# A change to a kernel

A Trainium2 kernel in Tile. Each change is traced through the code before it is run; then its result is given, and at the end why.

## The inputs

From the reference program:

~~~python
D_MODEL = 1024
BATCH = 1
SEQ = 256
DEPTH = 2
POOL_WINDOWS = (2, 4, 8, 16)
N_POOL_GROUPS = len(POOL_WINDOWS)
POOL_WIDTH = D_MODEL // 2
POOL_GROUP = POOL_WIDTH // N_POOL_GROUPS
RET_HEADS = 4
RET_QK_DIM = 64
RET_V_DIM = 128
RET_WIDTH = RET_HEADS * RET_V_DIM
RET_CHUNK = 128
ROPE_BASE = 10000.0
AB_SPLITS = (POOL_WIDTH,
             POOL_WIDTH + RET_HEADS * RET_QK_DIM,
             POOL_WIDTH + 2 * RET_HEADS * RET_QK_DIM,
             POOL_WIDTH + 2 * RET_HEADS * RET_QK_DIM + RET_WIDTH)
AB_IN = POOL_WIDTH + 2 * RET_HEADS * RET_QK_DIM + 2 * RET_WIDTH
AB_OUT_IN = POOL_WIDTH + RET_WIDTH
HGRN_HEADS = 8
HGRN_EXPAND = 128
HGRN_FDIM = HGRN_HEADS * HGRN_EXPAND
HGRN_V_DIM = D_MODEL // HGRN_HEADS
HGRN_CHUNK = 32
C_SPLITS = (HGRN_FDIM, 2 * HGRN_FDIM, 2 * HGRN_FDIM + D_MODEL)
C_IN = 2 * HGRN_FDIM + 2 * D_MODEL
PEER_HEADS = 8
PEER_NKEYS = 128
PEER_EXPERTS = PEER_NKEYS * PEER_NKEYS
PEER_KEY_DIM = 256
PEER_HALF = PEER_KEY_DIM // 2
def setup_inputs(seed=0):
    out = dict(first_inputs(seed))
    for name, value in second_inputs(seed + 1).items():
        if name != "x":
            out[name + "_2"] = value
    return out
def setup_inputs(seed=0):
    import zlib
    import numpy as np
    out = dict(_drawn_inputs(seed))
    spreads = {}
    factors = {'pool_scale': 3.537,
     'ret_norm_g': 3.624,
     'hgrn_norm_g': 4.124,
     'rw_w2_2': 64.0,
     'rw_a0_2': 10.189,
     'rw_k_k_2': 55.206,
     'rw_gn_b_2': 35.241,
     'mla_g_qa_2': 6.234,
     'mla_g_kva_2': 4.417,
     'g_ple_2': 85.418,
     'rw_a2_2': 2.828,
     'rw_k_a_2': 5.958,
     'rw_gn_w_2': 6.972,
     'g_ffn_2': 3.335}
    for name, (base, spread) in spreads.items():
        noise = np.random.default_rng([zlib.crc32(name.encode()), seed]).standard_normal(out[name].shape)
        drawn = base * np.exp(spread * noise) if base else spread * noise
        out[name] = jnp.asarray(drawn.astype(out[name].dtype))
    for name, factor in factors.items():
        out[name] = (out[name] * factor).astype(out[name].dtype)
    return out
~~~

## The kernel

This version passes the check below. Parts that the changes do not touch are left out, as marked.

~~~python
import math
import numpy as np
from contextlib import ExitStack
import concourse.bass as bass
import concourse.bacc as bacc
import concourse.tile as tile
from concourse import mybir
from concourse.bass_utils import run_bass_kernel_spmd
import concourse._compat as _compat
def _quiet(msg, *args, **kwargs):
    pass
_compat.warn_once_per_call_stack = _quiet
# ... lines 13 to 22 left out
PSUM = bass.MemoryType.PSUM
T, D = 256, 1024
# ... lines 25 to 28 left out
class Kern:
    def __init__(self, tc, ctx):
        self.tc, self.nc, self.ctx = tc, tc.nc, ctx
        nc = self.nc
        self.const = ctx.enter_context(tc.tile_pool(name="const", bufs=1))
        self.pers = ctx.enter_context(tc.tile_pool(name="pers", bufs=1))
        self.strm = ctx.enter_context(tc.tile_pool(name="strm", bufs=1))
        self.dram = ctx.enter_context(tc.tile_pool(name="hdram", bufs=1, space=bass.MemoryType.DRAM))
        self.ps = ctx.enter_context(tc.tile_pool(name="ps", bufs=1, space=PSUM))
        c = self.const
# ... lines 39 to 54 left out
        self.eps["pi/2"] = t
    stop = None
    def start(self, I):
        nc = self.nc
        self.lnc = self.const.tile([128, 4, 2, 8], F32, name="lnc")
# ... lines 60 to 65 stand in the diff
        for i in range(4):
            self.put(x, 2 * i, 2, raw[:, i * 512:i * 512 + 512])
        return x
    def bank(self, tag, dt=F32, n=512):
        return self.ps.tile([128, n], dt, name="ps_" + tag, tag=tag, bufs={"a": 4, "b": 2, "c": 2}[tag])
    def load(self, src, n=2048):
        raw = self.strm.tile([128, 2048], F32, name="raw", tag="raw", bufs=2)[:, :n]
        self.nc.sync.dma_start(raw, src)
        return raw
    def split(self, raw, lo="v"):
        n = raw.shape[-1]
        hi = self.strm.tile([128, 1024], F32R, name="whi", tag="whi", bufs=4)[:, :n]
        low = self.strm.tile([128, 1024], F32R, name="wlo", tag="wlo", bufs=4)[:, :n]
        self.nc.scalar.copy(hi, raw)
        eng = self.nc.vector if lo == "v" else self.nc.gpsimd
        eng.tensor_tensor(low, raw, hi.bitcast(F32), op=ALU.subtract)
        return hi, low
    def mm3(self, out, whi, wlo, xhi, xlo, start, stop):
        mm = self.nc.tensor.matmul
        mm(out, whi, xhi, start=start, stop=False, skip_group_check=True)
        mm(out, whi, xlo, start=False, stop=False, skip_group_check=True)
        mm(out, wlo, xhi, start=False, stop=stop, skip_group_check=True)
    def fm(self, out, w, x):
        (whi, wlo), (xhi, xlo) = w, x
        for c in range(8):
            s = slice(c * 128, c * 128 + 128)
# ... lines 92 to 96 left out
    def put(self, dst, c, n, src, scale=None, tmp=None):
        nc = self.nc
        hi, lo = (d[:, c:c + n].rearrange("p c t -> p (c t)") for d in dst)
        if scale is not None:
            nc.scalar.activation(tmp, src, AF.Copy, scale=scale)
            src = tmp
        nc.scalar.copy(hi, src)
        nc.vector.tensor_tensor(lo, src, hi.bitcast(F32), op=ALU.subtract)
    def transposed(self, src, dst, c0=0, n=8):
        for c2 in range(0, n, 2):
# ... lines 107 to 113 left out
    def transposed_tb(self, half, src, dst, tb, g, b=None):
        nc = self.nc
        ts = slice(tb * 128, tb * 128 + 128)
# ... lines 117 to 147 left out
    def row(self, pool, src, n, name, tag=None, bufs=1):
# ... lines 149 to 151 left out
    def rstd(self, v, eps, scale=1.0):
        self.nc.scalar.activation(v, v, AF.Sqrt, bias=self.eps[eps], scale=scale)
        self.nc.vector.reciprocal(v, v)
    def rows(self, half, g, name):
# ... lines 156 to 164 left out
        for tb in range(2):
# ... lines 166 to 174 left out
    def store_h(self, tb, h, owed=None):
# ... lines 176 to 180 left out
    def scaled(self, dst, src, scale, bias=None):
# ... lines 182 to 189 left out
    def layernorm(self, half, h, acc, W, layer, k, then=None):
# ... lines 191 to 194 left out
        for tb in range(2):
# ... lines 196 to 230 left out
    def mixer_ab(self, x, W):
        nc = self.nc
        sub, add, mul = ALU.subtract, ALU.add, ALU.mult
        with ExitStack() as st:
            mx = st.enter_context(self.tc.tile_pool(name="mab", bufs=1))
# ... lines 236 to 252 left out
            R = []
            for n, nm in ((0, "qr"), (1, "kr")):
# ... lines 255 to 258 left out
                nc.vector.tensor_tensor(a, p, cos.unsqueeze(1).to_broadcast([128, 2, 256]), op=mul)
                nc.vector.tensor_tensor(b, p, sin.unsqueeze(1).to_broadcast([128, 2, 256]), op=mul)
                nc.vector.tensor_tensor(r[:, 0], a[:, 0], b[:, 1], op=sub)
                nc.vector.tensor_tensor(r[:, 1], a[:, 1], b[:, 0], op=add)
                R.append(r)
            qr, kr = R
            pv = [self.bank("a") for _ in range(2)]
            self.tm(pv, W["ab_tm"][0:2], x)
            v = mx.tile([128, 2, 512], F32, name="v")
            for tb in range(2):
                nc.scalar.copy(v[:, tb], pv[tb])
            pgt = [self.bank("a") for _ in range(2)]
            self.tm(pgt, W["ab_tm"][2:4], x)
            gs = mx.tile([128, 2, 512], F32, name="gs")
            for tb in range(2):
                nc.scalar.activation(gs[:, tb], pgt[tb], AF.Silu)
                nc.gpsimd.tensor_tensor(gs[:, tb], gs[:, tb], ng, op=mul)
            P0 = mx.tile([128, 4, 256], F32, name="P0")
# ... lines 277 to 287 stand in the diff
            for tb in range(2):
                po = self.bank("a")
                for h in range(4):
                    o, vs = po[:, h * 128:h * 128 + 128], slice(h * 128, h * 128 + 128)
# ... lines 292 to 296 left out
                for h in range(4):
                    nc.vector.bn_stats(s6[:, h], po[:, h * 128:h * 128 + 128])
                    nc.vector.bn_aggr(mv[:, h], s6[:, h])
                self.rstd(mv[:, :, 1], 1e-5)
                for h in range(4):
                    nc.vector.tensor_scalar(yb[:, tb, h * 128:h * 128 + 128], po[:, h * 128:h * 128 + 128],
# ... lines 303 to 307 left out
            for i in range(2):
                nc.scalar.copy(up[:, 2 * i:2 * i + 2, 16:272], pair(2 + i).rearrange("p (a t) -> p a t", a=2))
            sm = mx.tile([128, 2, 272], F32, name="sm")
            pp = mx.tile([128, 4, 256], F32, name="pp")
            for gi in range(4):
                src, lo, w = up[:, gi], 0, 1
                for k in range(gi + 1):
                    lo += w
                    dst = sm[:, k % 2]
                    nc.vector.tensor_tensor(dst[:, lo:272], src[:, lo:272], src[:, lo - w:272 - w], op=add)
                    src, w = dst, 2 * w
                nc.vector.tensor_tensor(pp[:, gi], src[:, 16:272], inv[:, gi], op=mul)
# ... lines 320 to 329 left out
    def mixer_c(self, x, W):
        nc = self.nc
        sub, add, mul = ALU.subtract, ALU.add, ALU.mult
        with ExitStack() as st:
            mx = st.enter_context(self.tc.tile_pool(name="mc", bufs=1))
# ... lines 335 to 354 left out
            P = mx.tile([128, 4, 4, 128], F32, name="P")
# ... lines 356 to 374 left out
            lf = big("lf")
            nc.scalar.activation(flat(lf), flat(f), AF.Ln)
# ... lines 377 to 379 left out
            nc.vector.tensor_tensor_scan(flat(b), keep.rearrange("p h c s -> p (h c s)"), flat(lf), 0.0,
# ... lines 381 to 384 left out
            nc.scalar.activation(dec.rearrange("p h c -> p (h c)").unsqueeze(2), last, AF.Exp)
            eb = big("lf")
            nc.vector.tensor_tensor(ch(eb), last.to_broadcast([128, 64, 32]), ch(b), op=sub)
            nc.scalar.activation(flat(eb), flat(eb), AF.Exp)
            ko = big("ko")
            nc.vector.tensor_tensor(flat(ko), flat(eb), flat(k), op=mul)
            en = big("lf")
            nc.scalar.activation(flat(en), flat(b), AF.Exp, scale=-1.0)
            ki = big("ki")
            nc.vector.tensor_tensor(flat(ki), flat(en), flat(k), op=mul)
            nc.scalar.activation(flat(b), flat(b), AF.Exp)
            qi = big("qi")
            for i in range(4):
# ... lines 398 to 419 stand in the diff
                        for h in range(4):
                            H = hh * 4 + h
                            nc.vector.scalar_tensor_tensor(Sn[:, H], S[c][:, H], dec[:, H, c:c + 1],
                                                           p[:, h * 128:h * 128 + 128], op0=mul, op1=add)
                S.append(Sn)
            for d in range(2):
                pv = [self.bank("a") for _ in range(2)]
                self.tm(pv, W["c_tm"][4 + 2 * d:6 + 2 * d], x)
                for tb in range(2):
                    s = slice(d * 512, d * 512 + 512)
                    nc.scalar.activation(gs[:, tb, s], pv[tb], AF.Silu)
                    nc.gpsimd.tensor_tensor(gs[:, tb, s], gs[:, tb, s], ng[:, s], op=mul)
            yb = mx.tile([128, 2, D], F32, name="yb")
            sq = mx.tile([128, 128], F32, name="sq", tag="sq", bufs=2)
            for tb in range(2):
                ss = mx.tile([128, 8], F32, name="ss", tag="ss", bufs=2)
                po = []
                for hh in range(2):
                    u = tb * 2 + hh
                    p = self.bank("c")
                    for h in range(4):
                        ts = slice(tb * 128, tb * 128 + 128)
                        nc.tensor.matmul(p[:, h * 128:h * 128 + 128], ki[:, hh * 4 + h, ts], qi[:, hh * 4 + h, ts],
                                         start=True, stop=True)
                    nc.vector.copy_predicated(P[:, u], blk.bitcast(U32).unsqueeze(1).to_broadcast([128, 4, 128]),
                                              p.rearrange("p (h t) -> p h t", h=4))
                    o = self.bank("a")
                    po.append(o)
                    for h in range(4):
                        H = hh * 4 + h
                        oh, hs = o[:, h * 128:h * 128 + 128], slice(H * 128, H * 128 + 128)
                        nc.tensor.matmul(oh, P[:, u, h], v[:, tb, hs], start=h == 0, stop=False, skip_group_check=True)
                    for h in range(4):
                        H = hh * 4 + h
                        for c in range(4):
                            C = tb * 4 + c
                            if C:
                                nc.tensor.matmul(o[c * 32:c * 32 + 32, h * 128:h * 128 + 128],
                                                 qi[:, H, C * 32:C * 32 + 32], S[C][:, H],
                                                 start=False, stop=h == 3, skip_group_check=True)
                    for h in range(4):
                        H = hh * 4 + h
# ... lines 462 to 464 left out
                for H in range(8):
                    hs = slice(H * 128, H * 128 + 128)
                    nc.vector.scalar_tensor_tensor(yb[:, tb, hs], po[H // 4][:, H % 4 * 128:H % 4 * 128 + 128],
                                                   ss[:, H:H + 1], gs[:, tb, hs], op0=mul, op1=mul)
            y = self.transposed(lambda tb, c: yb[:, tb, c * 128:c * 128 + 128], self.halves())
            half = lambda name: mx.tile([128, 512], F32, name=name, tag="S", bufs=7) if name != "h" else mx.tile(
                [128, 512], F32, name=name, tag="lnh", bufs=4)
            h = self.load_h(half, W)
            acc = [[self.bank("a") for _ in range(2)] for _ in range(2)]
            for d in range(2):
                self.tm([acc[0][d], acc[1][d]], W["c_out"][2 * d:2 * d + 2], y, outer=d == 1)
            return self.layernorm(half, h, acc, W, 1, 0)
    def block2(self, x, W):
        nc = self.nc
        sub, add, mul = ALU.subtract, ALU.add, ALU.mult
# ... lines 480 to 486 stand in the diff
                t = mx.tile(shape, dt, name=name)
                nc.scalar.dma_start(t, W[name])
                return t
            pm = [self.bank("a") for _ in range(2)]
            self.tm([p[:, :416] for p in pm], W["mla_tm"], x, w=416, outer=True)
            mu = const("rw_mu", [128, 15])
            cols = const("rw_cols", [128, 2 * 4 * 2 + 5 * 4])
# ... lines 494 to 501 stand in the diff
            nc.gpsimd.memset(ones, 0.0)
            for p in range(2):
                nc.gpsimd.memset(ones[64 * p:64 * p + 64, 64 * p:64 * p + 64], 1.0)
            keep = mx.tile([128, 8, 64], F16, name="keep")
            nc.gpsimd.memset(keep, 1.0)
            nc.gpsimd.memset(keep[:, :, 0:1], 0.0)
            def shifted(i, dst, n=2):
# ... lines 509 to 513 left out
                up, w = r3(gran("up")), r3(gran("sh"))
                nc.scalar.copy(up, r3(p))
# ... lines 516 to 518 left out
                for k in range(n):
                    c = 2 * i + k
                    nc.vector.scalar_tensor_tensor(dst[k], w[:, k], mu[:, c:c + 1], up[:, k], op0=mul, op1=add)
            slot = lambda name, tag: self.strm.tile([128, 1024], F32, name=name, tag=tag, bufs=4)
            flat2 = lambda t: t.rearrange("p a t -> p (a t)")
            gr = gran("mlag")
            nc.scalar.dma_start(gr[:, :384], bass.AP(tensor=W["mla_g"].tensor, offset=W["mla_g"].offset, ap=[[0, 128], [1, 384]]))
            rope = const("k_rope", [128, 2])
            cT = slot("cT", "whi")[:, :768].rearrange("p (c t) -> p c t", c=3)
            krT = [self.bank("c"), None]
            for tb in range(2):
                cn = gran("cn")
                s = self.strm.tile([128, 2], F32, name="rs", tag="rs", bufs=4)
                parts = (slice(0, 256), slice(256, 384))
                for i, ps in enumerate(parts):
                    nc.scalar.activation(cn[:, ps], pm[tb][:, ps], AF.Square, accum_out=s[:, i:i + 1])
                    self.rstd(s[:, i:i + 1], 1e-6, 1.0 / (256, 128)[i])
                    nc.vector.scalar_tensor_tensor(cn[:, ps], pm[tb][:, ps], s[:, i:i + 1], gr[:, ps], op0=mul, op1=mul)
                kr = pm[tb][:, 384:416].rearrange("p (a i) -> p a i", a=2)
# ... lines 538 to 545 left out
            cs = gran("cs").rearrange("p (a t) -> p a t", a=2)
# ... lines 547 to 566 left out
            lwa = mx.tile([128, 2, 256], F32, name="lwa")
# ... lines 568 to 570 left out
            def cut(i, dst):
# ... lines 572 to 574 left out
                for tb in range(2):
                    nc.scalar.copy(dst[tb][:, f:f + 2], w[:, :, tb * 128:tb * 128 + 128])
# ... lines 577 to 585 left out
            for tb in range(2):
# ... lines 587 to 589 left out
                q2 = gran("q2")
                nc.scalar.activation(q2, flat(kkT[tb]), AF.Square)
                p = self.bank("c")
                mm(p, ones, q2, start=True, stop=True)
                n2 = gran("n2")
# ... lines 595 to 598 left out
            Vt = []
            for tb in range(2):
# ... lines 601 to 603 left out
                t = gran("Vt")
                nc.scalar.copy(t, p)
                Vt.append(t)
            ksum, O = [None, None], [g4("O") for _ in range(2)]
            S = [None, None]
            PR = {}
            def prep(d, tb):
# ... lines 611 to 626 stand in the diff
                nc.vector.tensor_scalar(flat(lw), flat(lw), -math.exp(-0.5), None, op0=mul)
                yield
                b = g4("b")
                fb, fl = flat(b), flat(lw)
                if d:
                    fb, fl = fb[:, ::-1], fl[:, ::-1]
# ... lines 633 to 642 stand in the diff
                AR = mx.tile([128, 4, 2, 128], F32, name="AR", tag="AR", bufs=2)
                nc.vector.scalar_tensor_tensor(AR[:, :, 0], lw, -1.0, kkT[tb], op0=mul, op1=mul)
                nc.gpsimd.tensor_tensor(AR[:, :, 1], b, rT[tb], op=mul)
                yield
                bt, kt = g4("bt"), g4("kt")
                nc.gpsimd.tensor_tensor(flat(bt), flat(kkT[tb]), flat(a), op=mul)
                nc.gpsimd.tensor_tensor(flat(bt), flat(bt), flat(e3), op=mul)
# ... lines 650 to 652 left out
                if fresh:
                    ksum[tb] = g4("ksum")
                    kd = ksum[tb]
                else:
                    kd = a
                nc.vector.scalar_tensor_tensor(flat(kd), flat(a), 1.0, flat(kT[tb]), op0=add, op1=mul)
                nc.vector.tensor_tensor(flat(kt), flat(kd), flat(e3), op=mul)
                if not fresh:
# ... lines 661 to 667 stand in the diff
                        nc.tensor.transpose(p[:, f * 128:f * 128 + 128], src[:, f] if n else AR[:, f, 0], self.ident)
                    if n == 0:
# ... lines 670 to 692 stand in the diff
                pL = self.bank("b")
                for u in range(4):
                    nc.tensor.transpose(pL[:, u * 128:u * 128 + 128], gm[:, u, 0], self.ident)
                L = gran("L")
                nc.scalar.copy(L, pL)
                bc = lambda k, dd: msk[:, dd, 2 + k].unsqueeze(1).to_broadcast([128, 4, 128])
                idb = self.ident.unsqueeze(1).to_broadcast([128, 4, 128])
                N, M = gran("N"), gran("M")
# ... lines 701 to 705 left out
                for u, (f, q) in enumerate(units):
                    mm(pY[:, u * 128:u * 128 + 128], gm[:, u, 2], Vt[tb][:, f * 128:f * 128 + 128], start=True, stop=True)
                nc.scalar.copy(AY[:, :, 0:4:3],
                               pY.rearrange("p (f a c) -> p f a c", f=2, a=4)[:, :, 0:4:3])
                yield
                for k in range(1, 6):
# ... lines 712 to 714 left out
                    us = [slice(u * 128, u * 128 + 128) for u in range(4)]
                    for u in range(4):
                        mm(pP[:, us[u]], E[:, u], N[:, us[u]], start=True, stop=True)
                    nc.scalar.copy(Ps, u4(pP))
                    yield
                    pN = self.bank("b")
                    for u in range(4):
                        mm(pN[:, us[u]], M[:, us[u]], Ps[:, u], start=True, stop=True)
                    if k < 5:
                        pM = self.bank("c")
                        for u in range(4):
                            mm(pM[:, us[u]], Ps[:, u], M[:, us[u]], start=True, stop=True)
# ... lines 727 to 731 left out
                for u, (f, q) in enumerate(units):
                    mm(pX[:, u * 128:u * 128 + 128], N[:, u * 128:u * 128 + 128],
                       AY[:, f % 2, 2 * q:2 * q + 2].rearrange("p a c -> p (a c)"), start=True, stop=True)
                X = gran("MX")
                nc.scalar.copy(X, pX)
                yield
                po = self.bank("b")
                for u, (f, q) in enumerate(units):
                    us = slice(u * 128, u * 128 + 128)
                    mm(po[:, us], X[:, us], gm[:, u, 1], start=u == 0, stop=False, skip_group_check=True)
                for u, (f, q) in enumerate(units):
                    us = slice(u * 128, u * 128 + 128)
                    mm(po[64 * q:64 * q + 64, us], Vt[tb][:, f * 128 + q * 64:f * 128 + q * 64 + 64], gm[:, u, 3],
                       start=False, stop=True, skip_group_check=True)
                pv = po.rearrange("p (f q t) -> p f q t", f=2, q=2)
                fs = slice(2 * hq, 2 * hq + 2)
                for q in range(2):
                    a, b = slice(64 * q, 64 * q + 64), slice(64 - 64 * q, 128 - 64 * q)
                    if d == tb:
                        nc.scalar.copy(O[tb][a, fs], pv[a, :, q])
                    else:
# ... lines 753 to 769 stand in the diff
                yield
            def state(d, tb):
                R = PR[d, tb]
                for c in ((1, 0) if d else (0, 1)):
                    GU = R["G"][c, 0]
                    first = S[d] is None
# ... lines 776 to 802 stand in the diff
                gens = list(gens)
                while gens:
                    for g in list(gens):
                        try:
# ... lines 807 to 811 left out
            def rwkv():
                order = [(0, 0), (1, 1), (0, 1), (1, 0)]
                yield from prep(*order[0])
                for n, (d, tb) in enumerate(order):
# ... lines 816 to 819 left out
            def finish():
                flat = lambda t: t.rearrange("p f t -> p (f t)")
                for tb in range(2):
                    p = self.bank("b")
                    mm(p, ones, flat(O[tb]), start=True, stop=True)
                    nc.vector.scalar_tensor_tensor(flat(O[tb]), p, -1.0 / 64, flat(O[tb]), op0=mul, op1=add)
                    q2 = gran("q2")
                    nc.scalar.activation(q2, flat(O[tb]), AF.Square)
                    p = self.bank("c")
                    mm(p, ones, q2, start=True, stop=True)
                    sd = gran("sd")
                    nc.scalar.activation(sd, p, AF.Sqrt, bias=self.eps[64e-5], scale=1.0 / 64)
                    nc.vector.reciprocal(sd, sd)
                    nc.vector.tensor_tensor(flat(O[tb]), flat(O[tb]), sd, op=mul)
                    bo = g4("bo")
# ... lines 835 to 851 left out
            def mla():
# ... lines 853 to 855 left out
                PB = self.strm.tile([128, 2048], F32, name="raw", tag="raw", bufs=2).rearrange("p (b a t) -> p b a t", b=2, a=2)
                vt = slot("mv", "wlo").rearrange("p (b f) -> p b f", b=2)
# ... lines 858 to 862 left out
                for g in range(2):
                    qT = slot("qT", "whi").rearrange("p (h t) -> p h t", h=4)
                    kT2 = slot("kT2", "wlo").rearrange("p (h t) -> p h t", h=4)
                    for n, dst in ((0, qT), (1, kT2)):
# ... lines 867 to 874 left out
                        for q in range(2):
                            nc.scalar.copy(dst[0:64, q:4:2], p[64 * q:64 * q + 64])
                        yield
                    p = self.bank("a").rearrange("p (a t) -> p a t", a=2)
                    for i in range(2):
                        fs = slice(512 + 256 * i + 128 * g, 640 + 256 * i + 128 * g)
                        for c in range(2):
                            mm(p[:, i], wq[:, c, fs], cT[:, c], start=c == 0, stop=c == 1)
                    r = gran("qr").rearrange("p (a t) -> p a t", a=2)
                    nc.vector.tensor_tensor(r[:, 0], p[:, 0], cosT, op=mul)
                    nc.vector.tensor_tensor(r[:, 1], p[:, 1], sinT, op=mul)
                    for j in range(4):
                        js = slice(32 * j, 32 * j + 32)
                        nc.vector.tensor_tensor(qT[64:96, j], r[js, 0], r[js, 1], op=add)
                    nc.scalar.copy(kT2[64:96], krr[:32, 0].unsqueeze(1).to_broadcast([32, 4, 256]))
                    yield
                    for j in range(4):
                        h = 4 * g + j
                        p = self.bank("a").rearrange("p (a t) -> p a t", a=2)
                        for tb in range(2):
                            mm(p[:, tb], qT[:96, j, tb * 128:tb * 128 + 128], kT2[:96, j], start=True, stop=True)
                        st4 = mx.tile([128, 2, 2], F32, name="st4", tag="st4", bufs=3)
                        nc.vector.tensor_reduce(st4[:, 0], p, axis=AX.X, op=ALU.max)
                        nc.vector.tensor_scalar(st4[:, 0], st4[:, 0], -(96 ** -0.5), None, op0=mul)
                        P, PT = PB[:, j % 2, 0].rearrange("p (a t) -> p a t", a=2), PB[:, j % 2, 1]
                        for tb in range(2):
                            nc.scalar.activation(P[:, tb], p[:, tb], AF.Exp, bias=st4[:, 0, tb:tb + 1], scale=96 ** -0.5,
# ... lines 902 to 905 left out
                        yield
                        p = self.bank("a")
                        for kb in range(2):
                            for tb in range(2):
# ... lines 910 to 922 stand in the diff
                pass
            if self.stop == "rw":
                finish()
                self.dump = yr
                return
# ... lines 928 to 930 left out
            gates = [[[None, None], [None, None]] for _ in range(2)]
            for n in range(2):
                for d in range(2):
                    p = [self.bank("a") for _ in range(2)]
                    self.tm(p, W["gates_tm"][(2 * n + d) * 2:(2 * n + d) * 2 + 2], x)
                    for tb in range(2):
                        gates[n][tb][d] = gran("gate")
# ... lines 938 to 941 left out
            for d in range(2):
                for n, y in ((1, ym), (0, yr)):
                    p = [self.bank("a") for _ in range(2)]
# ... lines 945 to 951 left out
            h = self.load_h(gran, W)
            x = self.halves()
            m = self.transposed(lambda tb, c: merged[tb][c // 4][:, c % 4 * 128:c % 4 * 128 + 128], self.halves())
            for d in range(2):
                p = [self.bank("a") for _ in range(2)]
# ... lines 957 to 963 left out
    def tail(self, half, h, acc, W, out):
        nc = self.nc
        add, mul = ALU.add, ALU.mult
        x = self.halves()
        for tb in range(2):
# ... lines 969 to 974 left out
        for d in range(2):
# ... lines 976 to 980 left out
            pg = [self.bank("a") for _ in range(2)]
# ... lines 982 to 987 left out
        for tb in range(2):
# ... lines 989 to 992 left out
    def peer(self, x, W, n, after):
        nc, tc = self.nc, self.tc
        w_q, keysT, u, v = (W[f"{k}{n}"] for k in ("wq", "keys", "u", "v"))
        sub, add, mul, eq = ALU.subtract, ALU.add, ALU.mult, ALU.is_equal
        NEG = -3.0e38
        with ExitStack() as st:
            big = st.enter_context(tc.tile_pool(name="peer", bufs=1))
# ... lines 1000 to 1092 left out
            def gslab(s, ch):
                if ch == 0:
                    Gs[s] = big.tile([128, 32, 256], F32, name="G", tag="G", bufs=2)
                G = Gs[s]
# ... lines 1097 to 1109 left out
                pg = self.bank("c")
# ... lines 1111 to 1115 left out
                nc.scalar.activation(G[:, :, t0:t0 + 16], pg.rearrange("p (t b) -> p b t", t=16), AF.Copy,
                                     scale=2.0 ** -15)
            acts = {}
            def U(j, lo):
# ... lines 1120 to 1126 left out
            def V(j, lo, todo):
                raw = self.load(v[j])
                C = acts.pop(j)
                G = Gs[j // 16]
# ... lines 1131 to 1136 left out
                for i in range(2):
                    vhi, vlo = self.split(raw[:, i * 1024:i * 1024 + 1024], lo)
                    for tb in range(2):
                        s = slice(i * 256 + tb * 128, i * 256 + tb * 128 + 128)
                        for d in range(2):
                            if acc[tb][d] is None:
                                acc[tb][d] = self.bank("a")
                            ds = slice(d * 512, d * 512 + 512)
# ... lines 1145 to 1176 left out
    def mm3t(self, out, xhi, xlo, whi, wlo, start, stop):
        mm = self.nc.tensor.matmul
        mm(out, xhi, whi, start=start, stop=False, skip_group_check=True)
        mm(out, xhi, wlo, start=False, stop=False, skip_group_check=True)
        mm(out, xlo, whi, start=False, stop=stop, skip_group_check=True)
# ... lines 1182 to 1198 left out
def k_ab():
# ... lines 1200 to 1202 left out
    t = np.arange(T)[None, :] - np.arange(128)[:, None]
    dec = [np.where(t >= 0, (1.0 - 2.0 ** (-5.0 - h)) ** np.maximum(t, 0), 0.0) * 0.125 for h in range(4)]
    cnt = [np.tile(1.0 / np.minimum(np.arange(T) + 1.0, w), (128, 1)) for w in (2, 4, 8, 16)]
    return np.concatenate([np.cos(ang), np.sin(ang)] + dec + cnt, 1).astype(f)
def k_blk(n):
    i = np.arange(128)
    return ((i[None, :] >= i[:, None]) & (i[None, :] // n == i[:, None] // n)).astype(np.float32)
def k_rw():
    i = np.arange(128)
    r, c = i[:, None], i[None, :]
    same = r // 64 == c // 64
    out = np.zeros((128, 2, 8, 128), np.float16)
    for d in range(2):
        before = (r < c) if d == 0 else (r > c)
# ... lines 1217 to 1222 left out
def lay_ab(w):
    q, k = (w[:, 512 + 256 * i:768 + 256 * i].reshape(1024, 4, 2, 32).transpose(0, 2, 1, 3).reshape(1024, 256) for i in range(2))
    return lay_fm(np.concatenate([q, k, w[:, :512]], 1)), lay_tm(w[:, 1024:2048])
def lay_u(t):
    return np.ascontiguousarray(t.reshape(128, 64, 2, 8, 128).transpose(1, 4, 2, 3, 0)).reshape(64, 128, 2048)
def lay_v(t):
    return np.ascontiguousarray(t.reshape(128, 64, 2, 1024).transpose(1, 0, 2, 3)).reshape(64, 128, 2048)
def lay_fm(w):
    n = w.shape[1] // 256
    return np.ascontiguousarray(w.reshape(8, 128, n, 2, 128).transpose(2, 1, 3, 0, 4)).reshape(n, 128, 2048)
def lay_keys(k):
    return np.ascontiguousarray(k.reshape(16, 128, 128).transpose(2, 0, 1)).reshape(128, 2048)
def layouts(I):
    L = {}
    x = I["x"][0]
# ... lines 1238 to 1243 stand in the diff
    L["ret_norm_g"] = I["ret_norm_g"][0]
    L["ab_out"] = lay_tm(I["ab_w_out"][0])
    L["ln_g"], L["ln_b"] = I["ln_g"], I["ln_b"]
    L["ln_cols"] = np.stack([np.stack([col(I[n][l, k], 8) for n in ("ln_g", "ln_b")], 1) for l in range(2) for k in range(2)], 1)
    L["rms_cols"] = np.stack([col(I[n][0], 8) for n in ("g_mix_2", "g_ffn_2", "g_ple_2")], 1)
    w = I["c_w_in"][0]
    L["c_fm"] = lay_fm(np.concatenate([w[:, 1024:2048], w[:, :1024]], 1))
    L["c_tm"] = lay_tm(w[:, 2048:])
    L["c_out"] = lay_tm(I["c_w_out"][0])
    L["hgrn_lb"] = np.ascontiguousarray(I["hgrn_lb"].reshape(2, 8, 128).transpose(2, 0, 1))
# ... lines 1254 to 1257 left out
    order = np.concatenate([np.arange(1536, 1792), np.arange(512, 1024), np.arange(512), np.arange(1024, 1536),
                            np.arange(1792, 1920)])
    L["rw_fm"] = lay_fm(rw[:, order[:1792]])
    L["rw_last"] = np.ascontiguousarray(rw[:, order[1792:]].reshape(8, 128, 128).transpose(1, 0, 2)).reshape(128, 1024)
    L["rw_mu"] = col(I["rw_mu_2"][0][order], 15)
    L["rw_cols"] = np.concatenate([col(v.reshape(-1), v.size // 128) for v in (
        I["rw_w0_2"][0], I["rw_a0_2"][0], I["rw_k_k_2"][0], I["rw_k_a_2"][0], I["rw_r_k_2"][0], I["rw_gn_w_2"][0],
        I["rw_gn_b_2"][0])], 1)
    L["rw_w2"] = I["rw_w2_2"][0].reshape(128, 512)
    L["rw_a2"] = I["rw_a2_2"][0].reshape(128, 512)
# ... lines 1268 to 1270 left out
    L["mla_tm"] = np.ascontiguousarray(w[:, :416].reshape(2, 4, 128, 416).transpose(0, 2, 1, 3)).reshape(2, 128, 1664)
    L["gates_tm"] = lay_tm(w[:, 416:])
    L["mla_g"] = np.concatenate([I["mla_g_qa_2"][0], I["mla_g_kva_2"][0]])
    q = I["mla_w_qup_2"][0].reshape(256, 8, 96)
    q = np.concatenate([q[..., :64].reshape(256, 512), q[..., 64:].reshape(256, 256),
                        np.concatenate([q[..., 80:], q[..., 64:80]], -1).reshape(256, 256)], 1)
    L["mla_wq"] = np.ascontiguousarray(q.reshape(2, 128, 1024).transpose(1, 0, 2)).reshape(128, 2048)
# ... lines 1278 to 1302 left out
~~~

## The check

Each version is built for the chip and then run in the instruction-level simulator with its race detector on. The run must end, and the outputs must be finite and agree with the reference within bounds. A version can fail by a data race, a semaphore race, a deadlock, NaN or inf, wrong values, a read of memory that it has not written, or a refusal by the build. The simulator fills memory that was never written with NaN and refuses most reads of bytes that still belong to an earlier tile. Tile gives a tile its slot at its first write; tiles of one tag take their slots in the order in which the code first writes them, while other ready work may be reordered; a deadlock over slots is found when the kernel is built.

## Change 1, to the kernel above

~~~diff
--- before.py
+++ after.py
@@ -60,6 +60,8 @@
         nc.scalar.dma_start(self.lnc, I["ln_cols"])
         self.rmc = self.const.tile([128, 3, 8], F32, name="rmc")
         nc.scalar.dma_start(self.rmc, I["rms_cols"])
+        self.rowm = self.const.tile([128, 6], F32, name="rowm")
+        nc.scalar.dma_start(self.rowm, I["k_rows"])
         self.hd, self.owed = I["x"], None
         raw = self.load(I["xT"])
         x = self.halves()
@@ -277,11 +279,12 @@
             P1 = mx.tile([128, 4, 128], F32, name="P1")
             for h in range(4):
                 p = self.bank("a")
-                hs = slice(32 * h, 32 * h + 32)
+                kz = mx.tile([128, 2, 256], F32, name="kz", tag="kz", bufs=2)
+                nc.scalar.activation(kz, kr, AF.Copy, scale=self.rowm[:, h:h + 1])
                 for a in range(2):
-                    nc.tensor.matmul(p[:, 0:256], kr[hs, a, 0:128], qr[hs, a, :], start=a == 0, stop=a == 1)
+                    nc.tensor.matmul(p[:, 0:256], kz[:, a, 0:128], qr[:, a, :], start=a == 0, stop=a == 1)
                 for a in range(2):
-                    nc.tensor.matmul(p[:, 256:384], kr[hs, a, 128:256], qr[hs, a, 128:256], start=a == 0, stop=a == 1)
+                    nc.tensor.matmul(p[:, 256:384], kz[:, a, 128:256], qr[:, a, 128:256], start=a == 0, stop=a == 1)
                 nc.vector.tensor_tensor(P0[:, h], p[:, 0:256], dec[:, h], op=mul)
                 nc.vector.tensor_tensor(P1[:, h], p[:, 256:384], dec[:, h, 0:128], op=mul)
             yb = mx.tile([128, 2, 512], F32, name="yb")
@@ -398,22 +401,26 @@
                 nc.vector.tensor_tensor(qi[:, 2 * i:2 * i + 2], pair(4 + i), b[:, 2 * i:2 * i + 2], op=mul)
             gs = mx.tile([128, 2, D], F32, name="gs")
             ng = self.row(mx, W["hgrn_norm_g"], D, "ng")
-            kot = mx.tile([128, 2, D], F32, name="kot")
+            kot = {}
             for tb in range(2):
+                for c2 in range(2):
+                    kot[tb, c2] = mx.tile([128, 2, D], F32, name="kot", tag=("f", "lf")[c2])
                 for hh in range(2):
                     p = self.bank("c")
                     for h in range(4):
                         nc.tensor.transpose(p[:, h * 128:h * 128 + 128], ko[:, hh * 4 + h, tb * 128:tb * 128 + 128], self.ident)
-                    nc.scalar.copy(kot[:, tb, hh * 512:hh * 512 + 512], p)
+                    for c in range(4 - tb):
+                        nc.scalar.activation(kot[tb, c // 2][:, c % 2, hh * 512:hh * 512 + 512], p, AF.Copy,
+                                             scale=self.rowm[:, c:c + 1])
             S = [None]
             for c in range(7):
-                tb, r = c // 4, slice(c % 4 * 32, c % 4 * 32 + 32)
+                tb, kc = c // 4, kot[c // 4, c % 4 // 2][:, c % 2]
                 Sn = mx.tile([128, 8, 128], F32, name="S", tag="S", bufs=7)
                 for hh in range(2):
                     p = self.bank("bc"[c % 2])
                     for h in range(4):
                         hs = slice((hh * 4 + h) * 128, (hh * 4 + h) * 128 + 128)
-                        nc.tensor.matmul(p[:, h * 128:h * 128 + 128], kot[r, tb, hs], v[r, tb, hs], start=True, stop=True)
+                        nc.tensor.matmul(p[:, h * 128:h * 128 + 128], kc[:, hs], v[:, tb, hs], start=True, stop=True)
                     if c == 0:
                         nc.scalar.copy(Sn[:, hh * 4:hh * 4 + 4], p.rearrange("p (h e) -> p h e", h=4))
                     else:
@@ -480,7 +487,7 @@
         mm = nc.tensor.matmul
         with ExitStack() as st:
             mx = st.enter_context(self.tc.tile_pool(name="mb", bufs=1))
-            NG = 46
+            NG = 39
             gran = lambda name, dt=F32: mx.tile([128, 512], dt, name=name, tag="g", bufs=NG)
             g4 = lambda name: gran(name).rearrange("p (f t) -> p f t", f=4)
             def const(name, shape, dt=F32):
@@ -494,8 +501,14 @@
             w0 = cols[:, 0:8].rearrange("p (d f) -> p d f", d=2)
             a0 = cols[:, 8:16].rearrange("p (d f) -> p d f", d=2)
             k_k, k_a, r_k, gn_w, gn_b = (cols[:, 16 + 4 * i:20 + 4 * i] for i in range(5))
-            w2 = const("rw_w2", [128, 512])
-            a2 = const("rw_a2", [128, 512])
+            w2, a2 = (mx.tile([128, 2, 512], F32, name=n) for n in ("w2", "a2"))
+            for t, n in ((w2, "rw_w2"), (a2, "rw_a2")):
+                nc.gpsimd.memset(t, 0.0)
+                for d in range(2):
+                    nc.scalar.dma_start(t[64 * d:64 * d + 64, d], W[n][64 * d:64 * d + 64])
+            bz, kz = (mx.tile([128, 4, 2, 128], F32, name=n) for n in ("bz", "kz"))
+            nc.gpsimd.memset(bz, 0.0)
+            nc.gpsimd.memset(kz, 0.0)
             g2 = const("rw_g2", [128, 512])
             msk = const("k_rw", [128, 2, 8, 128], F16)
             ones = mx.tile([128, 128], F32, name="ones")
@@ -611,16 +624,15 @@
                 flat = lambda t: t.rearrange("p f t -> p (f t)")
                 r = {}
                 ts = slice(tb * 128, tb * 128 + 128)
-                ds = slice(64 * d, 64 * d + 64)
                 p = self.bank("c")
                 for f in range(4):
-                    mm(p[:, f * 128:f * 128 + 128], w2[ds, f * 128:f * 128 + 128], lwa[ds, 0, ts], start=True, stop=True)
+                    mm(p[:, f * 128:f * 128 + 128], w2[:, d, f * 128:f * 128 + 128], lwa[:, 0, ts], start=True, stop=True)
                 lw = g4("lw")
                 for f in range(4):
                     nc.scalar.activation(lw[:, f], p[:, f * 128:f * 128 + 128], AF.Sigmoid, bias=w0[:, d, f:f + 1])
                 p = self.bank("c")
                 for f in range(4):
-                    mm(p[:, f * 128:f * 128 + 128], a2[ds, f * 128:f * 128 + 128], lwa[ds, 1, ts], start=True, stop=True)
+                    mm(p[:, f * 128:f * 128 + 128], a2[:, d, f * 128:f * 128 + 128], lwa[:, 1, ts], start=True, stop=True)
                 a = g4("a")
                 for f in range(4):
                     nc.scalar.activation(a[:, f], p[:, f * 128:f * 128 + 128], AF.Sigmoid, bias=a0[:, d, f:f + 1])
@@ -633,10 +645,11 @@
                 nc.vector.tensor_tensor_scan(fb, keep.rearrange("p c s -> p (c s)"), fl, 0.0, op0=mul, op1=add)
                 nc.vector.tensor_tensor(flat(lw), flat(b), flat(lw), op=sub)
                 nc.scalar.activation(flat(lw), flat(lw), AF.Exp)
-                Wd = mx.tile([128, 4, 2], F32, name="Wd", tag="Wd", bufs=3)
+                Wd = mx.tile([128, 2, 4, 2], F32, name="Wd", tag="Wd", bufs=3)
+                nc.gpsimd.memset(Wd, 0.0)
                 for q in range(2):
-                    src = b[64 * q:64 * q + 64].rearrange("p f (c s) -> p f c s", c=2)[:, :, :, 0 if d else 63]
-                    nc.scalar.activation(Wd[64 - 64 * q:128 - 64 * q], src, AF.Exp)
+                    src = b[64 * q:64 * q + 64].rearrange("p f (c s) -> p c f s", c=2)[:, :, :, 0 if d else 63]
+                    nc.scalar.activation(Wd[64 - 64 * q:128 - 64 * q, :, :, q], src, AF.Exp)
                 e3 = g4("e3")
                 nc.scalar.activation(flat(e3), flat(b), AF.Exp, scale=-1.0)
                 nc.scalar.activation(flat(b), flat(b), AF.Exp)
@@ -661,7 +674,11 @@
                     nc.gpsimd.tensor_tensor(flat(ksum[tb]), flat(ksum[tb]), flat(kd), op=add)
                 yield
                 AY = [gran("AY").rearrange("p (f a c) -> p f a c", f=2, a=4) for _ in range(2)]
-                Bt, Kt = gran("Bt"), gran("Kt")
+                Bt, Kt = [gran("Bt") for _ in range(2)], [gran("Kt") for _ in range(2)]
+                for src, dst in ((bt, bz), (kt, kz)):
+                    for q in range(2):
+                        qs = slice(64 * q, 64 * q + 64)
+                        nc.scalar.copy(dst[qs, :, q], src[qs])
                 for n, src in ((0, None), (1, bt), (2, kt)):
                     p = self.bank("c")
                     for f in range(4):
@@ -670,23 +687,23 @@
                         for hq in range(2):
                             nc.scalar.copy(AY[hq][:, :, 1:3], p[:, hq * 256:hq * 256 + 256].rearrange("p (f q c) -> p f q c", f=2, q=2))
                     else:
-                        nc.scalar.copy((Bt, Kt)[n - 1], p)
-                PR[d, tb] = dict(AR=AR, bt=bt, kt=kt, AY=AY, Bt=Bt, Kt=Kt, Wd=Wd, Q=g4("Q"), MX={}, G={}, U={})
+                        for c in range(2):
+                            nc.scalar.activation((Bt, Kt)[n - 1][c], p, AF.Copy, scale=self.rowm[:, 4 + c:5 + c])
+                PR[d, tb] = dict(AR=AR, AY=AY, Bt=Bt, Kt=Kt, Wd=Wd, Q=g4("Q"), G={})
                 yield
             def batch(d, tb, hq):
                 R = PR[d, tb]
-                AR, bt, kt, AY = R["AR"], R["bt"], R["kt"], R["AY"][hq]
+                AR, AY = R["AR"], R["AY"][hq]
                 F = (2 * hq, 2 * hq + 1)
                 units = [(f, q) for f in F for q in range(2)]
                 gm = mx.tile([128, 4, 4, 128], F32, name="gm", tag="gm", bufs=2)
                 u4 = lambda t: t.rearrange("p (u t) -> p u t", u=4)
                 m2 = msk[:, d, 0:2].unsqueeze(1).to_broadcast([128, 2, 2, 128])
                 for u, (f, q) in enumerate(units):
-                    qs = slice(64 * q, 64 * q + 64)
                     p = self.bank("a")
-                    rhs = AR[qs, f].rearrange("p a t -> p (a t)")
-                    mm(p[:, 0:256], bt[qs, f], rhs, start=True, stop=True)
-                    mm(p[:, 256:512], kt[qs, f], rhs, start=True, stop=True)
+                    rhs = AR[:, f].rearrange("p a t -> p (a t)")
+                    mm(p[:, 0:256], bz[:, f, q], rhs, start=True, stop=True)
+                    mm(p[:, 256:512], kz[:, f, q], rhs, start=True, stop=True)
                     nc.vector.tensor_tensor(gm[:, u].rearrange("p (a b) t -> p a b t", a=2),
                                             p.rearrange("p (a b t) -> p a b t", a=2, b=2), m2, op=mul)
                 yield
@@ -753,17 +770,19 @@
                         nc.vector.tensor_tensor(O[tb][a, fs], pv[a, :, q], O[tb][a, fs], op=add)
                     nc.vector.tensor_tensor(R["Q"][b, fs], pv[b, :, q], AR[a, fs, 1], op=add)
                 for c in range(2):
-                    cs = slice(64 * c, 64 * c + 64)
                     pg = self.bank("c")
-                    for u, (f, q) in enumerate(units):
-                        rows = slice(64 - 64 * q, 128 - 64 * q)
-                        hs = slice(f * 128 + q * 64, f * 128 + q * 64 + 64)
-                        o = (f % 2) * 128
-                        ma = u * 128 + (64 if q == 0 else 0)
-                        xa = u * 128 + (0 if q == 0 else 64)
-                        mm(pg[rows, o:o + 64], X[cs, ma:ma + 64], R["Bt"][cs, hs], start=True, stop=True)
-                        mm(pg[rows, o + 64:o + 128], R["Bt"][cs, hs], X[cs, xa:xa + 64], start=True, stop=False, skip_group_check=True)
-                        mm(pg[rows, o + 64:o + 128], R["Kt"][cs, hs], Vt[tb][cs, hs], start=False, stop=True, skip_group_check=True)
+                    Bc, Kc = R["Bt"][c], R["Kt"][c]
+                    for q in range(2):
+                        for f in F:
+                            u = 2 * (f % 2) + q
+                            rows = slice(64 - 64 * q, 128 - 64 * q)
+                            hs = slice(f * 128 + q * 64, f * 128 + q * 64 + 64)
+                            o = (f % 2) * 128
+                            ma = u * 128 + (64 if q == 0 else 0)
+                            xa = u * 128 + (0 if q == 0 else 64)
+                            mm(pg[rows, o:o + 64], X[:, ma:ma + 64], Bc[:, hs], start=True, stop=True)
+                            mm(pg[rows, o + 64:o + 128], Bc[:, hs], X[:, xa:xa + 64], start=True, stop=False, skip_group_check=True)
+                            mm(pg[rows, o + 64:o + 128], Kc[:, hs], Vt[tb][:, hs], start=False, stop=True, skip_group_check=True)
                     if (c, 0) not in R["G"]:
                         R["G"][c, 0] = gran("GU").rearrange("p (f a k) -> p f a k", f=4, a=2)
                     nc.scalar.copy(R["G"][c, 0][:, fs].rearrange("p f a k -> p (f a k)"), pg[:, 0:256])
@@ -776,27 +795,28 @@
                     lastc = tb == 1 - d and c == 1 - d
                     if not first:
                         po = self.bank("b")
-                        for f in range(4):
-                            for q in range(2):
-                                b, a = slice(64 - 64 * q, 128 - 64 * q), slice(64 * q, 64 * q + 64)
-                                mm(po[a, f * 64:f * 64 + 64], S[d][b, f], R["Q"][b, f, c * 64:c * 64 + 64], start=True, stop=True)
+                        for q in range(2):
+                            for f in range(4):
+                                mm(po[64 * q:64 * q + 64, f * 64:f * 64 + 64], S[d][:, f, q], R["Q"][:, f, c * 64:c * 64 + 64],
+                                   start=True, stop=True)
                         nc.vector.tensor_tensor(O[tb][:, :, c * 64:c * 64 + 64], O[tb][:, :, c * 64:c * 64 + 64],
                                                 po[:, :256].rearrange("p (f t) -> p f t", f=4), op=add)
                     if lastc:
                         continue
-                    Sn = mx.tile([128, 4, 64], F32, name="S", tag="S", bufs=3)
-                    Wb = R["Wd"][:, :, c:c + 1].to_broadcast([128, 4, 64])
-                    if first:
-                        nc.vector.tensor_tensor(Sn, GU[:, :, 1], Wb, op=mul)
-                    else:
-                        nc.vector.tensor_tensor(Sn, S[d], GU[:, :, 1], op=add)
+                    Sn = mx.tile([128, 4, 2, 64], F32, name="S", tag="S", bufs=3)
+                    Wb = R["Wd"][:, c].unsqueeze(3).to_broadcast([128, 4, 2, 64])
+                    s1 = GU[:, :, 1]
+                    if not first:
                         ps = self.bank("c")
-                        for f in range(4):
-                            for q in range(2):
-                                b = slice(64 - 64 * q, 128 - 64 * q)
-                                mm(ps[b, f * 64:f * 64 + 64], GU[b, f, 0], S[d][b, f], start=True, stop=True)
-                        nc.vector.tensor_tensor(Sn, Sn, ps[:, :256].rearrange("p (f k) -> p f k", f=4), op=add)
-                        nc.vector.tensor_tensor(Sn, Sn, Wb, op=mul)
+                        for q in range(2):
+                            for f in range(4):
+                                mm(ps[64 - 64 * q:128 - 64 * q, f * 64:f * 64 + 64], GU[:, f, 0], S[d][:, f, q], start=True, stop=True)
+                        s1 = mx.tile([128, 4, 64], F32, name="s1", tag="s1", bufs=2)
+                        for q in range(2):
+                            b = slice(64 - 64 * q, 128 - 64 * q)
+                            nc.gpsimd.tensor_tensor(s1[b], S[d][b, :, q], GU[b, :, 1], op=add)
+                        nc.vector.tensor_tensor(s1, s1, ps[:, :256].rearrange("p (f k) -> p f k", f=4), op=add)
+                    nc.vector.tensor_tensor(Sn, s1.unsqueeze(2).to_broadcast([128, 4, 2, 64]), Wb, op=mul)
                     S[d] = Sn
                     yield
             def interleave(*gens):
@@ -910,13 +930,12 @@
                                 o = kb * 256 + tb * 128
                                 nc.tensor.transpose(p[:, o:o + 128], P[:, tb, kb * 128:kb * 128 + 128], self.ident)
                         nc.scalar.copy(PT, p)
-                        if j % 2 == 0:
+                        if j % 2:
                             po = self.bank("a")
-                        q = slice(64 * (j % 2), 64 * (j % 2) + 64)
-                        for kb in range(2):
-                            mm(po[q, :256], vt[:, kb, h * 64:h * 64 + 64], PT[:, kb * 256:kb * 256 + 256],
-                               start=kb == 0, stop=kb == 1)
-                        if j % 2:
+                            for kb in range(2):
+                                for q in range(2):
+                                    mm(po[64 * q:64 * q + 64, :256], vt[:, kb, (h - 1 + q) * 64:(h + q) * 64],
+                                       PB[:, q, 1, kb * 256:kb * 256 + 256], start=kb == 0, stop=kb == 1)
                             self.put(ym, h // 2, 1, po[:, :256])
                         yield
             for _ in interleave(rwkv(), mla()):
@@ -1238,6 +1257,8 @@
     L["x"] = x
     L["xT"] = np.ascontiguousarray(x.reshape(T, 8, 128).transpose(2, 1, 0)).reshape(128, 2048)
     L["k_ab"] = k_ab()
+    i = np.arange(128)[:, None]
+    L["k_rows"] = np.concatenate([i // 32 == np.arange(4), i // 64 == np.arange(2)], 1).astype(np.float32)
     L["ab_fm"], L["ab_tm"] = lay_ab(I["ab_w_in"][0])
     L["pool_w"] = np.ascontiguousarray(I["pool_w"][0].transpose(1, 0, 2))
     L["pool_scale"] = col(I["pool_scale"][0], 4)
~~~

### Trace

1. The hunks in diff order:
 - start: new const tile `rowm` [128,6], loaded from `I["k_rows"]`.
 - mixer_ab: new `kz` [128,2,256], tag kz, bufs 2. Score matmuls go from 32 rows to 128 rows.
 - mixer_c: the single `kot` becomes four tiles of [128,2,1024] on tags "f" and "lf". State matmuls read 128 rows. PSUM tags b and c are used.
 - block2: NG 46 to 39, zero-padded `w2`, `a2`, and shared `bz`, `kz` [128,4,2,128].
 - prep: full-row LoRA matmuls, `Wd` [128,2,4,2] with memset, `Bt` and `Kt` doubled and masked, fills of `bz`/`kz`, and a shorter PR dict.
 - batch: full-row Gram matmuls, and the G loop reordered by q.
 - state: `S` [128,4,2,64], new `s1` on GpSimd.
 - mla: both heads of a pair are multiplied at odd j.
 - layouts: `k_rows`.

2. Mask contents. `i // 32 == np.arange(4)` gives [128,4] and `i // 64 == np.arange(2)` gives [128,2], so the concatenation is [128,6]. Columns 0..3 select 32-row groups and columns 4, 5 select halves. `self.rowm[:, 4 + c:5 + c]` reaches column 5 at most. The DRAM declaration is in left-out lines. The load in `start` precedes every use under that name.

3. mixer_ab. Does a masked `kr` give head h alone? `lay_ab` orders columns as (half, head, 32), so head h occupies rows 32h..32h+31 in each half a. `kz` has zeros elsewhere, and 0 times a finite `qr` adds nothing. h=0 keeps rows 0..31 and h=3 keeps rows 96..127. The Trainium skill's ScalarE page allows a [128,1] per-partition scale. Tag kz has two slots of 2 KiB, each freed by the four matmuls of its own trip, so h=2 waits only on h=0. In the bank, columns 0:256 finish (stop at a=1) before the start at 256:384. Values hold.

4. mixer_c, tiles and slots. The pool is `tc.tile_pool(name="mc", bufs=1)`, and the new call `mx.tile([128, 2, D], F32, name="kot", tag=("f", "lf")[c2])` passes no bufs, so each tag has one slot. Each tile is 2*1024*4 = 8192 bytes. First-write order on tag f is: the old `f`, kot[0,0], kot[1,0]. On tag lf it is: lf, eb, en, kot[0,1], kot[1,1]. The old tiles' printed uses precede the transposes. The body of `big` is left out, but the new calls take the pool's count.

5. mixer_c, the fill loop by hand. PSUM tag c has two banks; label its tiles in this section in order.
 - tb=0, hh=0: c1 holds four transposes; activations for c=0,1 write kot[0,0] and c=2,3 write kot[0,1]. c1 is then free.
 - tb=0, hh=1: c2, likewise.
 - tb=1, hh=0: c3 takes c1's bank and is transposed. `range(4 - tb)` is 0,1,2: c=0,1 write kot[1,0], c=2 writes kot[1,1].
 - tb=1, hh=1: c4 takes c2's bank, same destinations.
 The first write of kot[1,0] needs the f slot, which kot[0,0] holds until its last reader is done.

6. Who reads kot[0,0]? In the state loop `kc = kot[c // 4, c % 4 // 2][:, c % 2]`: c=0 reads kot[0,0][:,0], c=1 reads kot[0,0][:,1], c=2 and c=3 read kot[0,1], and c=4,5 read kot[1,0], c=6 reads kot[1,1]. All these readers come after the fill loop. Could the scheduler pull them forward? c=0 uses `self.bank("bc"[0])`, tag b, so its eight matmuls can run while c3 and c4 are pending. That gives progress for c=0.

7. c=1 uses `self.bank("bc"[1])`, tag c. Its hh=0 tile is c5. Tiles of one tag are first written in code order, so c5 comes after c3 and c4 and must take the bank of one of them. c3's release requires its activations into kot[1,0] (and kot[1,1]). Those require the f slot, hence the release of kot[0,0]. That requires the c=1 matmuls, whose output is c5 and c6. Chain: c5 waits on c3, c3 waits on the kot[1,0] write, that waits on kot[0,0]'s release, and that waits on the matmul writing c5. Could c4 be freed instead? Its activations write the same kot[1,0], so it is stuck too. Both c banks are held, and no third exists: `{"a": 4, "b": 2, "c": 2}`. The cycle closes on itself.

8. Did the previous form have this? There `kot` was one tile of its own tag holding both tb, so c3 and c4 drained at once. The wait on kot[0,0] is new. Running c=2 or c=3 early does not help either: c=3 needs tag c, and kot[0,0] is still waiting on c=1.

9. block2 padding. `w2` and `a2` are memset to 0, then rows 64d..64d+63 of plane d are loaded; the other half stays zero, so full `lwa` rows add nothing. `bz` and `kz` fill rows qs of plane q only, with the rest from the memset. The driver's interleaving around the shared tiles is left out. NG at 39 cannot be counted from the printed lines.

10. State. `Wd` is zeroed, then rows 64-64q..127-64q of column q are written, which are `S`'s rows for q. Thus `S[d][:, f, q]` is zero on the other half and the 128-row products agree with the old 64-row ones. `s1` is written on both halves from SBUF only, legal on GpSimd; the PSUM add is on VectorE. Removed dict keys bt, kt, MX, U are not read in the printed lines.

11. mla. At odd j, `PB[:, q, 1]` holds PT for j-1 (q=0) and j (q=1). Value slices (h-1+q)*64 match. The two column halves have start at kb=0 in different quadrants, so neither clears the other.

12. Weighing. The circular wait in mixer_c follows from one-slot tags f and lf, two c banks, and code order of first writes; it does not depend on timing. It would be met while the build allocates slots, before any value is computed. The other hunks show no printed fault. The forecast is a deadlock over slots, found at build.

Verdict before the run: it deadlocks (chance of passing: 4 in 100).

### Result

The version deadlocked.

~~~text
DeadlockException: Deadlock detected!
Tile kot_11688 (needed by I-11695, InstActivation from kernel.py::413) is waiting for a slot of tag 'f' of pool 'mc' (bufs=1); all of that tag's slots are held by kot_11668.
Tile ps_c_11720 (needed by I-11721, InstMatmult from kernel.py::423) is waiting for a slot of tag 'c' of pool 'ps' (bufs=2); all of that tag's slots are held by ps_c_11690, ps_c_11698.
Tile whi_12265 (needed by I-12267, InstTensorCopy from kernel.py::81) is waiting for a slot of tag 'whi' (without tag= or offset=, a tile's tag is its name) of pool 'strm' (bufs=4); all of that tag's slots are held by whi_12197, whi_12201, whi_12207, whi_12211.
Tile raw_12420 (needed by I-12421, InstDMACopy from kernel.py::75) is waiting for a slot of tag 'raw' (without tag= or offset=, a tile's tag is its name) of pool 'strm' (bufs=2); all of that tag's slots are held by raw_12263, raw_12273.
If the tiles on a line above must be live at the same time, raise bufs= for their tag or give some of them another tag.
  line 1320, in kernel: with tile.TileContext(nc) as tc:
~~~

## Trying a fix

Steps 5 to 8 found this: kot_11688 is kot[1,0], waiting on kot_11668; ps_c_11720 is the c=1 state tile behind ps_c_11690 and ps_c_11698. Tag "lf" would close likewise through c=3. A repair must keep all four tb=0 products off tag "c".

~~~diff
--- before.py
+++ after.py
@@ -418,5 +418,5 @@
                 Sn = mx.tile([128, 8, 128], F32, name="S", tag="S", bufs=7)
                 for hh in range(2):
-                    p = self.bank("bc"[c % 2])
+                    p = self.bank("bc"[c // 4])
                     for h in range(4):
                         hs = slice((hh * 4 + h) * 128, (hh * 4 + h) * 128 + 128)
~~~

Chunks 0 to 3 now use tag "b", whose banks drain into Sn without touching the second kot pair. Both first kot tiles are then released, the two full "c" banks drain, and chunks 4 to 6 follow on "c". The seven S slots hold every state, and no space is added. The values are unchanged. The main risk is a second slot deadlock in block2, where NG falls to 39 and its driver is left out. Chance of passing: 73 in 100.

The patched version passed the check.

The pass confirms that the slot cycle is gone and that NG = 39 builds with this driver; it was not run on a chip. The patch cures the fault and adds no copy or tile. It gives up the alternation of banks: chunks 0 to 3 now share the two "b" banks, so chunk 1 waits for chunk 0's drains. The word "must" in the try holds only while the fill loop's tags, the slot counts and the order of the code stay. Giving each of the four `kot` tiles a slot of its own would also break the cycle, at 8 KiB per partition for each added slot; whether that fits was not tried. Two new tags with one slot each in place of "f" and "lf" would not, since `kot[1,0]` would still wait for `kot[0,0]`.

## Why change 1 failed

The deciding rule is the stated order of first writes within a tag, together with one slot on each of "f" and "lf" and two "c" banks: a drain that needs a slot cannot wait for a matmul that needs the drain's own bank. The order comes from the check's description, the counts from the code and the message. The starting kernel had a single `kot` with its own tag holding both `tb`, so every drain could finish.

On a chip. The build stops while the instructions are being ordered, so no program exists and nothing reaches a chip.

The trace in hindsight. The forecast was right, and by the real cause. Step 7 decided it. Step 4 inferred one slot per tag with the body of `big` left out; the message confirms `bufs=1` for "f". Step 9 left the NG=39 count and the driver's interleaving open; the patched version passes with both unchanged. The message's other two lines, on "whi" and "raw", are waits that the trace did not list; the patch leaves those counts alone and passes, so they are not faults of their own.

To carry over. When a change moves a buffer onto tags with fewer slots than it has tiles, list the readers that free each slot and the PSUM tag those readers write. Then check that the banks of that tag are not all held, in code order, by tiles whose drains wait directly or through others for those readers.
